# A change to a kernel

A Trainium2 kernel in raw Bass. Each change is traced through the code before it is run; then its result is given, and at the end why.

## The inputs

From the reference program:

~~~python
D_MODEL = 1024
BATCH = 1
SEQ = 256
DEPTH = 2
CHUNK = 64
HEAD_DIM = 64
N_MIXERS = 4
HEADS_PER_GROUP = 4
GROUP_W = HEADS_PER_GROUP * HEAD_DIM
D_MIX = N_MIXERS * GROUP_W
Q_BLOCK = 128
SWA_KV_HEADS = 2
SWA_WINDOW_CHUNKS = 2
KV_W_SWA = SWA_KV_HEADS * HEAD_DIM
CHUNK_LEFT = 8
REL_CLIP = 128
ALIBI_MAX_BIAS = 8.0
D_FF_DENSE = 2816
N_EXPERTS = 8
TOP_K = 2
D_FF_EXPERT = 3584
RMS_EPS = 1e-6
COL_SIZES = (GROUP_W, GROUP_W, GROUP_W,
             GROUP_W, KV_W_SWA, KV_W_SWA,
             GROUP_W, GROUP_W, GROUP_W,
             GROUP_W, GROUP_W, GROUP_W, HEADS_PER_GROUP)
IN_COLS = sum(COL_SIZES)
kernel_name = "hybrid_chunk_causal_parallel_heads_moe"
_drawn_inputs = setup_inputs
def setup_inputs(seed: int = 0) -> dict:
    key = jax.random.key(seed)
    ks = jax.random.split(key, 20)
    n_dense = (DEPTH + 1) // 2
    n_moe = DEPTH // 2
    nrm = jax.random.normal
    f32 = jnp.float32
    return {
        "x": nrm(ks[0], (BATCH, SEQ, D_MODEL), f32),
        "g_mix": 1.0 + 0.02 * nrm(ks[1], (DEPTH, D_MODEL), f32),
        "w_in": nrm(ks[2], (DEPTH, D_MODEL, IN_COLS), f32) * D_MODEL ** -0.5,
        "b_f": jnp.linspace(2.0, 6.0, HEADS_PER_GROUP, dtype=f32)[None, :] + 0.1 * nrm(ks[3], (DEPTH, HEADS_PER_GROUP), f32),
        "g_q": 1.0 + 0.02 * nrm(ks[4], (DEPTH, 3, HEAD_DIM), f32),
        "g_k": 1.0 + 0.02 * nrm(ks[5], (DEPTH, 3, HEAD_DIM), f32),
        "swa_sinks": 0.5 * nrm(ks[6], (DEPTH, HEADS_PER_GROUP), f32),
        "rel_bias": 0.5 * nrm(ks[7], (DEPTH, HEADS_PER_GROUP, 2 * REL_CLIP + 1), f32),
        "g_out": 1.0 + 0.02 * nrm(ks[8], (DEPTH, N_MIXERS, GROUP_W), f32),
        "w_out": nrm(ks[9], (DEPTH, D_MIX, D_MODEL), f32) * D_MIX ** -0.5,
        "g_ffn": 1.0 + 0.02 * nrm(ks[10], (DEPTH, D_MODEL), f32),
        "w_ff_gate": nrm(ks[11], (n_dense, D_MODEL, D_FF_DENSE), f32) * D_MODEL ** -0.5,
        "w_ff_up": nrm(ks[12], (n_dense, D_MODEL, D_FF_DENSE), f32) * D_MODEL ** -0.5,
        "w_ff_down": nrm(ks[13], (n_dense, D_FF_DENSE, D_MODEL), f32) * D_FF_DENSE ** -0.5,
        "w_router": nrm(ks[14], (n_moe, D_MODEL, N_EXPERTS), f32) * D_MODEL ** -0.5,
        "w_exp_gate": nrm(ks[15], (n_moe, N_EXPERTS, D_MODEL, D_FF_EXPERT), f32) * D_MODEL ** -0.5,
        "w_exp_up": nrm(ks[16], (n_moe, N_EXPERTS, D_MODEL, D_FF_EXPERT), f32) * D_MODEL ** -0.5,
        "w_exp_down": nrm(ks[17], (n_moe, N_EXPERTS, D_FF_EXPERT, D_MODEL), f32) * D_FF_EXPERT ** -0.5,
    }
def setup_inputs(seed=0):
    import zlib
    import numpy as np
    out = dict(_drawn_inputs(seed))
    spreads = {}
    factors = {'g_q': 2.763, 'swa_sinks': 4.963}
    for name, (base, spread) in spreads.items():
        noise = np.random.default_rng([zlib.crc32(name.encode()), seed]).standard_normal(out[name].shape)
        drawn = base * np.exp(spread * noise) if base else spread * noise
        out[name] = __import__('jax').numpy.asarray(drawn.astype(out[name].dtype))
    for name, factor in factors.items():
        out[name] = (out[name] * factor).astype(out[name].dtype)
    return out
~~~

## The kernel

This version passes the check below. Parts that the changes do not touch are left out, as marked.

~~~python
from contextlib import ExitStack
import numpy as np
import concourse.bass as bass
from concourse import mybir
ALU = mybir.AluOpType
ACT = mybir.ActivationFunctionType
AX = mybir.AxisListType
F32 = mybir.dt.float32
F32R = mybir.dt.float32r
I32 = mybir.dt.int32
ds = bass.ds
P = 128
T = 256
NT = T // P
D = 1024
KD = D // P
L = 2
H = 4
HD = 64
GW = H * HD
EPS = 1e-6
SCALE = HD ** -0.5
NEG = -1e30
FD = 2816
FE = 3584
E = 8
# ... lines 27 to 29 left out
SC = 3 * P
ORDER = ["D", "A", "C", "B"]
COL0 = {"A": 0, "B": 768, "C": 1280, "D": 2048}
COLS = {"A": 768, "B": 512, "C": 768, "D": 772}
# ... lines 34 to 51 left out
FT = 512
QUARTERS = 4
# ... lines 54 to 65 left out
PUNIT = {unit: n for n, unit in enumerate(PROJECTIONS)}
ALL_PROJECTED = {g: max(n for (group, _), n in PUNIT.items() if group == g) for g in ORDER}
NPU = len(PUNIT)
NPF = NPU + 2
SUSE = {n: i for i, n in enumerate(["Dsum", "D", "Az", "Aw", "C", "B", "out"])}
NSU = len(SUSE)
C_ID, C_UP, C_NEGLOW = 0, 128, 128 + 257
# ... lines 73 to 78 left out
C_ALL = C_TOK + NT
G_MIX, G_FFN, G_OUT, G_Q, G_K = 0, L * KD, 2 * L * KD, 3 * L * KD, 3 * L * KD + 3 * L
G_ALL = G_K + 3 * L
NORMED = {(g, u): n for n, (g, u) in enumerate((g, u) for g in ORDER if g != "A" for u in range(2))}
SOFT = [g for g in ORDER if g != "A"]
FIRST_OUT = [("D", 0), ("A", 0)]
# ... lines 85 to 91 stand in the diff
    c[:, C_ID:C_ID + P] = p == np.arange(P)[None]
# ... lines 93 to 109 left out
def trunk(nc, x_in, g_mix, w_in, b_f, g_q, g_k, swa_sinks, rel_bias, g_out, w_out, g_ffn,
          w_ff_gate, w_ff_up, w_ff_down, w_router, w_exp_gate, w_exp_up, w_exp_down, consts, out):
    with ExitStack() as ctx:
        def sb(name, shape, dt=F32):
            return ctx.enter_context(nc.sbuf_tensor(name, shape, dt))
        def sem(name):
            return ctx.enter_context(nc.semaphore(name))
# ... lines 117 to 127 left out
        xs = sb("xs", [P, NT, D])
        hT, hT_r = sb_both("hT", [P, KD, T])
        con = sb("con", [P, C_ALL])
        gT = sb("gT", [P, G_ALL])
        qkT, qkT_r = sb_both("qkT", [P, 2, 4, T])
        vbuf, vbuf_r = sb_both("vbuf", [P, 2, NT, GW])
        stage, stage_r = sb_both("stage", [P, NT, 512])
        sq = sb("sq", [P, 512])
        obuf = sb("obuf", [P, NT, GW])
        osq = sb("osq", [P, NT, GW])
        grow = osq[0:G_ALL, NT - 1, GW - P:GW]
# ... lines 139 to 148 left out
        nsink = sb("nsink", [P, L, NT, H])
        wr = sb("wr", [P, KD, E])
# ... lines 151 to 157 stand in the diff
        sso = sb("sso", [P, NT])
        ro0 = sb("ro0", [P, NT])
        ro = sb("ro", [P, NT])
        fraw = sb("fraw", [P, NT, H])
# ... lines 162 to 175 left out
        mask = sb("mask", [P, NT, E])
        gates = sb("gates", [P, NT, E])
        slot = sb("slot", [P, NT, E])
        m1 = sb("m1", [P, NT])
        m2 = sb("m2", [P, NT])
        r1 = sb("r1", [P, NT])
        dm = sb("dm", [P, NT])
# ... lines 183 to 186 left out
        most = sb("most", [P, 1])
        cmax = sb("cmax", [P, 1], I32)
        ps = ctx.enter_context(nc.psum_tensor("ps", [P, 8, 512], F32))
# ... lines 190 to 209 left out
        xel_r = [slots(qf_r, 1), slots(hf_r, 1)]
# ... lines 211 to 216 stand in the diff
        hh_r = vbuf_r[:].rearrange("p a b c -> p a (b c)")
        hl_r = stage_r
        hid = [sq[:], obuf[:].rearrange("p a b -> p (a b)")]
        def win(l, g):
            return wmem[:, WIN[l][g]:WIN[l][g] + KD * COLS[g]].rearrange("p (k c) -> p k c", k=KD)
        def unit(u, k=KD, cols=FT):
            return wmem[:, u * UNIT:u * UNIT + k * cols].rearrange("p (k c) -> p k c", k=k)
        wo = wmem[:, 6 * UNIT:8 * UNIT].rearrange("p (k c) -> p k c", k=KD)
# ... lines 225 to 231 stand in the diff
        s_wd = [sem("w_in_D_second_half_loaded"), sem("w_in_D_values_loaded")]
        s_wo = [sem(f"w_out_{i}_loaded") for i in range(2)]
        s_raw = [[sem(f"set_{i}_{kind}_loaded") for kind in ("gate", "up", "down")] for i in range(2)]
        hi_ready = [sem(f"high_{kind}_ready") for kind in ("gate", "up", "down")]
        lo_ready = [sem(f"low_{kind}_ready") for kind in ("gate", "up", "down")]
# ... lines 237 to 242 left out
        gains_T = sem("gains_transposed")
        gains = sem("gains_ready")
        ssx_ready = sem("x_squares_summed")
        rx_part = sem("x_mean_ready")
        rx_ready = sem("x_rstd_ready")
        xs_ready = sem("x_scaled")
# ... lines 249 to 251 left out
        pr_free = [sem(f"projection_bank_{b}_read") for b in range(2)]
        sc_full = sem("scores_done")
        sc_free = sem("scores_read")
        sq_ready = sem("qk_squared")
# ... lines 256 to 275 left out
        u_full = sem("ffn_up_done")
        silu_ready = sem("ffn_silu_ready")
        h_ready = sem("ffn_hidden_ready")
# ... lines 279 to 284 left out
        x_added = sem("ffn_added")
        all_high = sem("ffn_in_high_again")
        all_low = sem("ffn_in_low_again")
        r_pe = sem("router_pe_step")
        r_dve = sem("router_dve_step")
# ... lines 290 to 311 left out
        def emptied(eng, l, name):
            n = FILL[name]
            eng.wait_ge(tr_free[n % 2], l * (NFILL // 2) + n // 2 + 1)
        def bank(name):
            return ps[:, 6 + FILL[name] % 2, :]
        def pbank(m):
            return ps[:, m % 2, :]
        DENSE_STEPS = FD // FT + 1
# ... lines 320 to 372 left out
        def scale_qk(eng, l, gi, g, t):
# ... lines 374 to 380 left out
            for b0, b1, s in ((0, 2, sq_), (2, nb, sk_)):
                dst = qkT[:, gi % 2, b0:b1, t * P:(t + 1) * P]
                src = bank((g, "qk", t))[:, b0 * P:b1 * P].rearrange("p (b c) -> p b c", c=P)
# ... lines 384 to 392 left out
        def _(sp):
# ... lines 394 to 405 stand in the diff
            def load_up(w, l, i, kind, f0, cols=FT):
                sp.dma_start(unit(SETS[l][i][kind], KD, cols), w[:, ds(f0, cols)].rearrange("(k p) c -> p k c", p=P)) \
                    .then_inc(s_raw[i][kind], 16)
            def load_down(w, l, i, f0, rows=FT):
                sp.dma_start(unit(SETS[l][i][2], rows // P, D), w[ds(f0, rows), :].rearrange("(k p) c -> p k c", p=P)) \
                    .then_inc(s_raw[i][2], 16)
# ... lines 412 to 427 stand in the diff
            sp.dma_start(bfr[:].rearrange("p l h -> p (l h)"),
                         bass.AP(tensor=b_f.tensor, offset=b_f.offset, ap=[[0, P], [1, L * H]])).then_inc(s_small, 16)
# ... lines 430 to 464 left out
            first_steps(0, *dense, FT // 2)
            for s in range(2, DENSE_STEPS):
# ... lines 467 to 473 stand in the diff
            load_w_in(1, "A")
            load_table(1)
            load_w_in(1, "C")
            sp.wait_ge(d_full, 2 * DENSE_STEPS)
# ... lines 478 to 497 left out
        def _(pe):
            ident = con[:, C_ID:C_ID + P]
            up = con[:, C_UP:C_UP + 257]
            neglow = con[:, C_NEGLOW:C_NEGLOW + 256]
            def open_fill(l, name):
                n = FILL[name]
                if n >= 2:
# ... lines 505 to 517 stand in the diff
                m = PUNIT[g, u]
# ... lines 519 to 525 stand in the diff
                        pe.wait_ge(s_win[g], 16 * (l + 1))
# ... lines 527 to 532 stand in the diff
                        mm = pe.matmul(pbank(m)[:, 0:cols], hT[:, k, t * P:(t + 1) * P], win(l, g)[:, k, c0:c0 + cols],
                                       start=(k == 0), stop=(k == KD - 1))
# ... lines 535 to 625 left out
            def out_project(l, t, g, kk):
# ... lines 627 to 637 left out
                for half in range(2):
                    mm = pe.matmul(ps[:, 2 * t + half, :], oT[:, t, k * P:(k + 1) * P], wo[:, k, half * 512:(half + 1) * 512],
                                   start=first, stop=last)
                    if last and t == 0:
# ... lines 642 to 653 stand in the diff
# ... lines 654 to 713 left out
# ... lines 714 to 724 stand in the diff
                emptied(pe, l, ("y", 2))
                emptied(pe, l, ("y", 3))
# ... lines 727 to 739 left out
            def transposes(bufs, cols, done, count):
                pe.wait_ge(h_ready, done)
                for b in range(cols // P):
                    mm = pe.transpose(ps[:, 2 * bufs, b * P:(b + 1) * P], hid[bufs][:, b * P:(b + 1) * P], ident)
                mm.then_inc(t_full, count)
            def down(l, i, step, bufs, t, cols, done, count, first=False, part_of=None):
                hi, lo = weight(HIGH[l][2], 2, cols), weight(SETS[l][i][2], 2, cols)
                pe.wait_ge(hl_ready, done)
                blocks = cols // P
                for b in part_of or range(blocks):
                    hhb, hlb = [a[:, bufs, b * P:(b + 1) * P] for a in (hh_r, hl_r)]
                    for half in range(2):
                        part = b * QUARTERS // blocks + (half if blocks < QUARTERS else 0)
                        if t == 0 and (half == 0 or blocks < QUARTERS):
                            pe.wait_ge(lo_ready[2], step * QUARTERS + (part + 1))
                        o, c = ps[:, YB[t] + half, :], slice(half * 512, (half + 1) * 512)
                        pe.matmul(o, hhb, hi[:, b, c], start=(first and b == 0), stop=False, skip_group_check=True)
                        pe.matmul(o, hhb, lo[:, b, c], start=False, stop=False, skip_group_check=True)
                        mm = pe.matmul(o, hlb, hi[:, b, c], start=False, stop=(b == blocks - 1), skip_group_check=True)
                if not part_of or blocks - 1 in part_of:
                    mm.then_inc(d_full, count)
            def all_tokens(l, n, first_step, use, parity):
                src = (xh_r, hT_r)
                def one(s, i, step, use_, _):
# ... lines 764 to 775 left out
                    gate_up(l, i, step, 0, src, 0, cols, 1)
                    if s:
# ... lines 778 to 819 stand in the diff
# ... lines 820 to 916 left out
        def _(act):
            def norm_read(l, name, i):
                y = name == "y"
                parts = y and l == 0
                t = i // 2
                filled(act, l, (name, i))
                for b in range(4):
                    k = 4 * (i % 2) + b
                    c = (G_FFN if y else G_MIX) + l * KD + k
                    ins = act.activation((xh_r if parts else hT)[:, k, t * P:(t + 1) * P],
                                         bank((name, i))[:, b * P:(b + 1) * P], ACT.Copy, scale=gT[:, c:c + 1])
                ins.then_inc(xh_ready if parts else tr_free[1], 1)
            def norm_square(l, name, t):
                y = name == "y"
                if y and t == 0:
                    act.wait_ge(pr_free[0], (l + 1) * (NPF // 2))
                    act.wait_ge(pr_free[1], (l + 1) * (NPF // 2))
                elif y:
                    act.wait_ge(sc_free, (l + 1) * NSU)
                elif l:
                    act.wait_ge(x_added, 2 * (t + 1))
                else:
                    act.wait_ge(s_x[t], 16)
                act.activation(squares[y][t], x[:, t, :], ACT.Square, accum_out=ssx[:, t:t + 1]).then_inc(ssx_ready, 1)
            def read_values(l, g, u):
                gi, m = ORDER.index(g), PUNIT[g, u]
# ... lines 943 to 951 stand in the diff
                cols = 384 if g == "B" else 512
# ... lines 953 to 959 stand in the diff
                act.wait_ge(f_act, 3 * l + 1)
                act.activation(fe[:], fa[:], ACT.Exp, scale=-1.0).then_inc(f_act, 1)
# ... lines 962 to 965 left out
            def softmax(l, g, h):
                if h == 0:
                    act.wait_ge(m_ready, 3 * l + SOFT.index(g) + 1)
                for t in range(NT):
                    c0, c1 = (0, P) if t == 0 else (P, SC)
# ... lines 971 to 993 left out
            def read_oT(l, g):
                filled(act, l, (g, "oT"))
                for kk in range(2):
                    k = 2 * CAT[g] + kk
                    c = G_OUT + l * 8 + k
                    ins = act.activation(oT[:, :, k * P:(k + 1) * P],
                                         bank((g, "oT"))[:, kk * T:(kk + 1) * T].rearrange("p (a c) -> p a c", a=NT),
# ... lines 1001 to 1017 stand in the diff
# ... lines 1018 to 1044 left out
                square_unit(l, "B", 1)
# ... lines 1046 to 1053 stand in the diff
                softmax(l, "B", 1)
# ... lines 1055 to 1058 left out
                read_oT(l, "C")
# ... lines 1060 to 1074 stand in the diff
                    act.wait_ge(g_full, step * 2 + 2)
                elif not first:
                    act.wait_ge((g_full, u_full, d_full)[kind], step * 2)
                for q in range(QUARTERS):
                    act.activation(quarter_r(HIGH[l][0 if last else kind], q, cols), quarter(SETS[l][i][kind], q, cols),
                                   ACT.Copy).then_inc(hi_ready[kind], 1)
            def first_high(l, kind):
# ... lines 1082 to 1111 stand in the diff
                for k in range(KD):
# ... lines 1113 to 1115 left out
                    act.activation(xeh_r[e % 2][:, k, :], ps[:, 4 + k // 4, (k % 4) * P:(k % 4 + 1) * P], ACT.Copy,
                                   scale=gT[:, c:c + 1]).then_inc(gx_act, 1)
# ... lines 1118 to 1163 left out
        def _(pool):
# ... lines 1165 to 1168 left out
            def rstd(mean, total, scale, out_, part, ready, value):
                pool.tensor_scalar(mean, total, scale, EPS, ALU.mult, ALU.add).then_inc(part, 1)
                pool.wait_ge(part, value)
                n = mean.shape[-1]
                pool.tensor_tensor(out_, mean, mhalf[:, 0:n], ALU.pow).then_inc(ready, 1)
            def norm(l, name):
                n = 2 * l + (name == "y")
                for t in range(NT):
# ... lines 1177 to 1183 stand in the diff
                pool.wait_ge(ssq_ready, n + 1)
                rstd(rq0[:, u, 0:k], ssq[:, u, 0:k], 1.0 / HD, rq[:, u, 0:k], rq_part, rq_ready, n + 1)
# ... lines 1186 to 1212 left out
            def attention(l):
# ... lines 1214 to 1227 left out
                norm(l, "y")
# ... lines 1229 to 1235 stand in the diff
                pool.wait_ge(idx_ready, e)
# ... lines 1237 to 1245 left out
            for t in range(NT):
# ... lines 1247 to 1249 left out
                for j in range(2):
                    pool.indirect_dma_start(xs[:, j, :], None, kept, bass.IndirectOffsetOnAxis(ap=spot[:, j, t:t + 1], axis=0)) \
                        .then_inc(s_pick, 16)
# ... lines 1253 to 1261 stand in the diff
                    for i in parts:
# ... lines 1263 to 1272 left out
                for i in parts:
                    t = i // 2
                    filled(dve, l, (name, i))
                    dve.tensor_tensor(hT[:, 0:4, t * P:(t + 1) * P], bank((name, i)).rearrange("p (b c) -> p b c", c=P),
                                      spread(gT[:, c0:c0 + 4], 4, P), ALU.mult).then_inc(tr_free[0], 1)
            def spread(ap, n, width):
                return ap.unsqueeze(2).broadcast_to([P, n, width])
            def copy_unit(l, u):
# ... lines 1281 to 1287 stand in the diff
                dve.wait_ge(sq_ready, n + 1)
                dve.tensor_reduce(ssq[:, u, 0:k], sq[:, 0:k * HD].rearrange("p (h c) -> p h c", c=HD), AX.X, ALU.add) \
                    .then_inc(ssq_ready, 1)
            def scale_unit(l, g, u):
                gi, m = ORDER.index(g), PUNIT[g, u]
                n = NORMED[g, u] + l * len(NORMED)
# ... lines 1294 to 1318 stand in the diff
                dve.tensor_tensor(fu[:], fraw[:], bfr[:, l:l + 1, :].broadcast_to([P, NT, H]), ALU.add).then_inc(f_dve, 1)
                dve.wait_ge(f_dve, 3 * l + 1)
                dve.tensor_scalar(fr[:], fu[:], -1.0, 0.0, ALU.mult, ALU.max).then_inc(f_dve, 1)
# ... lines 1322 to 1402 left out
            def add_out(l, t):
                if t:
                    dve.wait_ge(sc_full, (l + 1) * NSU)
                for half in range(2):
                    if not t:
                        dve.wait_ge(pr_full, l * NPF + NPU + half + 1)
                    xt = x[:, t, half * 512:(half + 1) * 512]
                    ins = dve.tensor_tensor(xt, ps[:, 2 * t + half, :], xt, ALU.add)
                    if not t:
                        ins.then_inc(pr_free[half], 1)
                if t:
                    ins.then_inc(sc_free, 1)
            def attention(l):
                if not l:
                    norm_read(l, "x", (0, 2))
# ... lines 1418 to 1423 stand in the diff
                forget_logits(l)
# ... lines 1425 to 1461 left out
                group_squares(l, "C")
# ... lines 1463 to 1470 stand in the diff
                group_squares(l, "B")
                group_scale(l, "B")
# ... lines 1473 to 1490 stand in the diff
            def stick_mask(l):
                m = con[:, C_AMASK:C_AMASK + SC].unsqueeze(1).broadcast_to([P, H, SC])
                dve.wait_ge(a_sp, 2 * l + 1)
                dve.tensor_tensor(L2s[l], L2s[l], m, ALU.mult).then_inc(a_sp, 1)
# ... lines 1495 to 1499 left out
            def low(l, i, kind, step, cols=FT, last=False):
                for q in range(QUARTERS):
                    dve.wait_ge(hi_ready[kind], step * QUARTERS + (q + 1))
                    u = SETS[l][i][kind]
                    dve.tensor_tensor(quarter_r(u, q, cols), quarter(u, q, cols),
                                      quarter_r(HIGH[l][0 if last else kind], q, cols), ALU.subtract).then_inc(lo_ready[kind], 1)
            def hidden(bufs, done, count, cols):
                dve.wait_ge(silu_ready, done)
# ... lines 1508 to 1513 stand in the diff
                                  ALU.subtract).then_inc(hl_ready, count)
# ... lines 1515 to 1526 stand in the diff
            def select(e):
# ... lines 1528 to 1534 left out
            routed = [0]
            def done(ins):
                routed[0] += 1
                ins.then_inc(r_dve, 1)
                dve.wait_ge(r_dve, routed[0])
            def largest_two(t):
# ... lines 1541 to 1554 left out
                                              op0=ALU.is_equal, op1=ALU.add))
# ... lines 1556 to 1562 stand in the diff
                dve.wait_ge(r_act, 1)
# ... lines 1564 to 1570 left out
# ... lines 1571 to 1594 stand in the diff
                dve.wait_ge(d_full, 2 * DENSE_STEPS - 1 + t)
# ... lines 1596 to 1602 stand in the diff
# ... lines 1603 to 1605 left out
            def places():
                rev = con[:, C_REV:C_REV + E].unsqueeze(1).broadcast_to([P, NT, E])
                count = [0]
                def done(ins):
                    count[0] += 1
                    ins.then_inc(pos_step, 1)
                    dve.wait_ge(pos_step, count[0])
# ... lines 1613 to 1730 left out
~~~

## The check

Each version is built for the chip and then run in the instruction-level simulator with its race detector on. The run must end, and the outputs must be finite and agree with the reference within bounds. A version can fail by a data race, a semaphore race, a deadlock, NaN or inf, wrong values, a read of memory that it has not written, or a refusal by the build. The simulator fills memory that was never written with NaN and refuses most reads of bytes that still belong to an earlier tile. The race detector takes semaphore waits and drains, with what follows from them, as order. Queue order serves between TensorE's matmuls and transposes, except in the row-tile case below; on another engine it does not order a compute instruction's write after an earlier compute instruction's read, whatever the distance. It also counts as data races, when nothing orders them, two engines on one PSUM bank and 32-partition quadrant, reads included; two matmuls from different row tiles of one tiling mode into one bank and quadrant; and two Pool instructions in which different Q7 cores both read or both write the same 16 partitions, the cores being counted from each operand's start partition. A wait on an engine's compute instruction covers its earlier compute instructions. Most reads of SBUF or PSUM bytes last written under another tensor's name are refused, padding included.

## Change 1, to the kernel above

~~~diff
--- before.py
+++ after.py
@@ -85,7 +85,7 @@
 LAST_OUT = [("B", 1), ("B", 1)]
 EXPS = {"D": 0, "A": H, "C": H + 1, "B": 2 * H + 1}
 NEXP = 3 * H + 1
-R_MASK, R_DIFF, R_COUNT, R_ALL = (9, 19), 20, 23, 30
+R_MASK, R_COUNT, R_DIFF, R_ALL = (9, 19), 22, 24, 31
 def shape_constants():
     c = np.zeros((P, C_ALL), np.float32)
     p = np.arange(P)[:, None]
@@ -151,7 +151,7 @@
         mhalf = sb("mhalf", [P, 8])
         ssx = sb("ssx", [P, NT])
         rx0 = sb("rx0", [P, NT])
-        rx = sb("rx", [P, NT])
+        rx = sb("rx", [P, 2 * L, NT])
         ssq = sb("ssq", [P, 2, 8])
         rq0 = sb("rq0", [P, 2, 8])
         rq = sb("rq", [P, 2, 8])
@@ -211,6 +211,8 @@
         osf = osq[:].rearrange("p a b -> p (a b)")
         sel = osf[:, 0:T].rearrange("p (a t) -> p a t", t=P)
         selg = osf[:, T:2 * T].rearrange("p (a t) -> p a t", t=P)
+        order = [ps[:, 0, 4 * E:5 * E], ps[:, 0, 8 * E:9 * E]]
+        total = ps[:, 0, 9 * E:10 * E]
         back = con[:, C_ALIBI:C_ALIBI + T]
         rows = con[:, C_ALIBI + T:C_ALIBI + T + D]
         ye = con[:, C_AMASK:C_AMASK + D]
@@ -225,7 +227,8 @@
         s_x = [sem(f"x_{t}_loaded") for t in range(NT)]
         s_id = sem("identity_loaded")
         s_con = sem("consts_loaded")
-        s_gain = sem("gain_rows_loaded")
+        s_gmix = sem("mix_gain_rows_loaded")
+        s_gain = sem("other_gain_rows_loaded")
         s_small = sem("biases_loaded")
         s_wr = sem("w_router_loaded")
         s_win = {g: sem(f"w_in_{g}_loaded") for g in ORDER}
@@ -394,12 +397,12 @@
             def load_w_in(l, g):
                 sp.dma_start(win(l, g), w_in[l, :, COL0[g]:COL0[g] + COLS[g]].rearrange("(k p) c -> p k c", p=P)) \
                     .then_inc(s_win[g], 16)
-            def load_w_in_d(l):
-                for k0, k1, c0, c1, done in ((0, 4, 0, 2 * GW, s_win["D"]), (4, KD, 0, 2 * GW, s_wd[0]),
-                                             (0, KD, 2 * GW, COLS["D"], s_wd[1])):
-                    sp.dma_start(win(l, "D")[:, k0:k1, c0:c1],
-                                 w_in[l, k0 * P:k1 * P, COL0["D"] + c0:COL0["D"] + c1].rearrange("(k p) c -> p k c", p=P)) \
-                        .then_inc(done, 16)
+            def load_w_in_d(l, part):
+                k0, k1, c0, c1, done = ((0, 4, 0, 2 * GW, s_win["D"]), (4, KD, 0, 2 * GW, s_wd[0]),
+                                        (0, KD, 2 * GW, COLS["D"], s_wd[1]))[part]
+                sp.dma_start(win(l, "D")[:, k0:k1, c0:c1],
+                             w_in[l, k0 * P:k1 * P, COL0["D"] + c0:COL0["D"] + c1].rearrange("(k p) c -> p k c", p=P)) \
+                    .then_inc(done, 16)
             def load_w_out(l, i):
                 sp.dma_start(wo[:, 4 * i:4 * i + 4, :],
                              w_out[l, 512 * i:512 * (i + 1), :].rearrange("(k p) c -> p k c", p=P)).then_inc(s_wo[i], 16)
@@ -412,16 +415,21 @@
             def load_table(l):
                 sp.wait_ge(s_ext, 16)
                 sp.dma_start(hankels[l], table_rows(l)).then_inc(s_tabc[l], 16)
-            for t in range(NT):
+            def load_x(t):
                 sp.dma_start(x[:, t, :], x_in[0, t * P:(t + 1) * P, :]).then_inc(s_x[t], 16)
+            def twice(rows):
+                return bass.AP(tensor=rows.tensor, offset=rows.offset, ap=[[HD, 3 * L], [0, 2], [1, HD]])
+            load_x(0)
             sp.dma_start(con[:, 0:P], consts[:, 0:P]).then_inc(s_id, 16)
-            sp.dma_start(grow[G_MIX:G_FFN, :], g_mix.rearrange("l (k c) -> (l k) c", c=P)).then_inc(s_gain, 16)
+            sp.dma_start(grow[G_MIX:G_FFN, :], g_mix.rearrange("l (k c) -> (l k) c", c=P)).then_inc(s_gmix, 16)
+            load_w_in_d(0, 0)
+            load_x(1)
+            load_w_in_d(0, 1)
+            load_w_in_d(0, 2)
             sp.dma_start(grow[G_FFN:G_OUT, :], g_ffn.rearrange("l (k c) -> (l k) c", c=P)).then_inc(s_gain, 16)
             sp.dma_start(grow[G_OUT:G_Q, :], g_out.rearrange("l g (k c) -> (l g k) c", c=P)).then_inc(s_gain, 16)
-            for half in range(2):
-                sp.dma_start(grow[G_Q:G_K, half * HD:(half + 1) * HD], g_q.rearrange("l i c -> (l i) c")).then_inc(s_gain, 16)
-                sp.dma_start(grow[G_K:G_ALL, half * HD:(half + 1) * HD], g_k.rearrange("l i c -> (l i) c")).then_inc(s_gain, 16)
-            load_w_in_d(0)
+            sp.dma_start(grow[G_Q:G_K, :].rearrange("p (a c) -> p a c", c=HD), twice(g_q)).then_inc(s_gain, 16)
+            sp.dma_start(grow[G_K:G_ALL, :].rearrange("p (a c) -> p a c", c=HD), twice(g_k)).then_inc(s_gain, 16)
             sp.dma_start(ext_rows[:, 0:RB - 1], rel_bias.rearrange("l h c -> (l h) c")[:, 1:RB]).then_inc(s_rel, 16)
             load_w_in(0, "A")
             sp.dma_start(con[:, P:C_ALL], consts[:, P:C_ALL]).then_inc(s_con, 16)
@@ -467,7 +475,8 @@
                 step(0, s % 2, (0, 1, 2), dense, s * FT - FT // 2, s)
             for done in (g_full, u_full, d_full):
                 sp.wait_ge(done, 2 * (DENSE_STEPS - 1))
-            load_w_in_d(1)
+            for part in range(3):
+                load_w_in_d(1, part)
             load_w_in(1, "B")
             sp.wait_ge(g_full, 2 * DENSE_STEPS)
             sp.wait_ge(u_full, 2 * DENSE_STEPS)
@@ -505,13 +514,19 @@
                     pe.wait_ge(tr_free[n % 2], l * (NFILL // 2) + n // 2)
             def norm(l, name, parts=range(4)):
                 for i in parts:
-                    t = i // 2
-                    if i % 2 == 0:
-                        pe.wait_ge(xs_ready, 2 * (2 * l + (name == "y")) + t + 1)
+                    t, half = i // 2, i % 2
+                    if name == "x" and l == 0:
+                        pe.wait_ge(s_x[t], 16)
+                    elif name == "x":
+                        pe.wait_ge(x_added, i + 1)
+                    elif t == 0:
+                        pe.wait_ge(pr_free[half], (l + 1) * (NPF // 2))
+                    else:
+                        pe.wait_ge(sc_free, (l + 1) * NSU)
                     open_fill(l, (name, i))
                     for b in range(4):
-                        k = 4 * (i % 2) + b
-                        mm = pe.transpose(bank((name, i))[:, b * P:(b + 1) * P], xs[:, t, k * P:(k + 1) * P], ident)
+                        k = 4 * half + b
+                        mm = pe.transpose(bank((name, i))[:, b * P:(b + 1) * P], x[:, t, k * P:(k + 1) * P], ident)
                     mm.then_inc(tr_full, 1)
             def project(l, g, u, halves=(0, 1)):
                 c0, cols, t = UNITS[g][u]
@@ -519,7 +534,6 @@
                 if 0 in halves:
                     if m < NT:
                         emptied(pe, l, ("x", 2 * m))
-                        emptied(pe, l, ("x", 2 * m + 1))
                     if m >= 2:
                         pe.wait_ge(pr_free[m % 2], l * (NPF // 2) + m // 2)
                     if u == 0:
@@ -527,6 +541,8 @@
                     if u == 2 and g == "D":
                         pe.wait_ge(s_wd[1], 16 * (l + 1))
                 for half in halves:
+                    if half and m < NT:
+                        emptied(pe, l, ("x", 2 * m + 1))
                     if half and u == 0 and g == "D":
                         pe.wait_ge(s_wd[0], 16 * (l + 1))
                     for k in range(4 * half, 4 * half + 4):
@@ -642,12 +658,24 @@
                         mm.then_inc(pr_full, 1)
                 if last and t == 1:
                     mm.then_inc(sc_full, 1)
+            def logits(t):
+                if t == 0:
+                    pe.wait_ge(s_wr, 16)
+                    emptied(pe, 1, ("y", 0))
+                    emptied(pe, 1, ("y", 1))
+                for k in range(KD):
+                    mm = pe.matmul(ps[:, t, 0:E], hT[:, k, t * P:(t + 1) * P], wr[:, k, :], start=(k == 0), stop=(k == KD - 1))
+                mm.then_inc(r_pe, 1)
             def attention(l):
-                norm(l, "x", (0, 1))
+                if l == 0:
+                    norm(l, "x", (0, 1))
                 project(l, "D", 0, (0,))
                 norm(l, "x", (2, 3))
                 project(l, "D", 0, (1,))
                 project(l, "D", 1)
+                if l == 0:
+                    pe.wait_ge(s_gain, 16 * 4)
+                    pe.transpose(ps[:, 2, 0:G_ALL], grow, con[0:G_ALL, C_ID:C_ID + G_ALL]).then_inc(gains_T, 1)
                 project(l, "A", 0)
                 qk_transposes(l, "D", 0)
                 qk_transposes(l, "D", 1)
@@ -714,11 +742,14 @@
                 out_project(l, 0, "B", 0)
                 out_project(l, 0, "B", 1)
                 out_project(l, 1, "A", 1)
+                norm(l, "y", (0, 1))
                 out_project(l, 1, "B", 0)
+                if l:
+                    logits(0)
                 out_project(l, 1, "B", 1)
-                norm(l, "y", (0, 1))
-                emptied(pe, l, ("y", 0))
-                emptied(pe, l, ("y", 1))
+                if l == 0:
+                    emptied(pe, l, ("y", 0))
+                    emptied(pe, l, ("y", 1))
             def second_norm(l):
                 norm(l, "y", (2, 3))
             def second_ready(l):
@@ -778,42 +809,46 @@
                         down(l, 1 - i, step - 1, 1, 1, hidden_cols(s - 1, l == 0), step * 2, 1, first=(s == 1))
                     transposes(0, cols, step * 2 + 1, 1)
                     gate_up(l, i, step, 1, src, 1, cols, 1)
+                    if l == 0 and s == n - 1:
+                        down(l, i, step, 0, 0, cols, step * 2 + 1, 1, part_of=(0, 1))
+                        transposes(1, cols, step * 2 + 2, 1)
+                        down(l, i, step, 0, 0, cols, step * 2 + 1, 1, part_of=(2, 3))
+                        down(l, i, step, 1, 1, cols, step * 2 + 2, 1, part_of=(0, 1))
+                        norm(1, "x", (0, 1))
+                        down(l, i, step, 1, 1, cols, step * 2 + 2, 1, part_of=(2, 3))
+                        return
                     down(l, i, step, 0, 0, cols, step * 2 + 1, 1, first=(s == 0))
                     transposes(1, cols, step * 2 + 2, 1)
                 steps(pe, one, n, first_step, use, parity)
-                down(l, (parity + n - 1) % 2, first_step + (n - 1), 1, 1, FT, first_step * 2 + 2 * n, 1)
+                if l:
+                    down(l, (parity + n - 1) % 2, first_step + (n - 1), 1, 1, FT, first_step * 2 + 2 * n, 1)
             pe.wait_ge(s_id, 16)
-            pe.wait_ge(s_gain, 16 * 7)
-            pe.transpose(ps[:, 0, 0:G_ALL], grow, con[0:G_ALL, C_ID:C_ID + G_ALL]).then_inc(gains_T, 1)
+            pe.wait_ge(s_gmix, 16)
+            pe.transpose(ps[:, 0, 0:G_FFN], grow[0:G_FFN, :], con[0:G_FFN, C_ID:C_ID + G_FFN]).then_inc(gains_T, 1)
             attention(0)
             all_tokens(0, DENSE_STEPS, 0, 0, 0)
             attention(1)
-            pe.wait_ge(s_wr, 16)
             every = up[:, P + 1:2 * P + 1]
-            def logits(t):
-                for k in range(KD):
-                    mm = pe.matmul(ps[:, t, 0:E], hT[:, k, t * P:(t + 1) * P], wr[:, k, :], start=(k == 0), stop=(k == KD - 1))
-                mm.then_inc(r_pe, 1)
             def first_gather(half, t):
+                pe.wait_ge(xs_ready, t + 1)
                 pe.wait_ge(sel_first, t + 1)
                 for b in range(4):
                     mm = pe.matmul(ps[:, 4 + half, b * P:(b + 1) * P], xs[:, t, (4 * half + b) * P:(4 * half + b + 1) * P],
                                    sel[:, t, :], start=(t == 0 and b == 0), stop=(t == NT - 1), skip_group_check=True)
                 if t == NT - 1:
                     mm.then_inc(gx_full, 1)
-            logits(0)
             pe.wait_ge(r_dve, R_MASK[0])
-            pe.matmul(ps[:, 2, 0:E], up[:, 1:P + 1], mask[:, 0, :], start=True, stop=True).then_inc(r_pe, 1)
-            pe.matmul(ps[:, 3, 0:2 * E].rearrange("p (a e) -> p a e", e=E), every, mask[:, 0:1, :].broadcast_to([P, 2, E]),
-                      start=True, stop=False, skip_group_check=True)
+            pe.matmul(order[0], up[:, 1:P + 1], mask[:, 0, :], start=True, stop=True).then_inc(r_pe, 1)
+            pe.matmul(ps[:, 0, 8 * E:10 * E].rearrange("p (a e) -> p a e", e=E), every,
+                      mask[:, 0:1, :].broadcast_to([P, 2, E]), start=True, stop=False, skip_group_check=True)
             second_norm(1)
             first_gather(0, 0)
             second_ready(1)
             logits(1)
             first_gather(1, 0)
             pe.wait_ge(r_dve, R_MASK[1])
-            pe.matmul(ps[:, 3, 0:E], up[:, 1:P + 1], mask[:, 1, :], start=False, stop=True, skip_group_check=True)
-            pe.matmul(ps[:, 3, E:2 * E], every, mask[:, 1, :], start=False, stop=True, skip_group_check=True).then_inc(r_pe, 1)
+            pe.matmul(order[1], up[:, 1:P + 1], mask[:, 1, :], start=False, stop=True, skip_group_check=True)
+            pe.matmul(total, every, mask[:, 1, :], start=False, stop=True, skip_group_check=True).then_inc(r_pe, 1)
             first_gather(0, 1)
             first_gather(1, 1)
             def index(e):
@@ -943,9 +978,10 @@
                 act.wait_ge(pr_full, l * NPF + m + 1)
                 if gi >= 2:
                     filled(act, l, (ORDER[gi - 2], "o"))
+                scale = rx[:, 2 * l, u - 2:u - 1]
                 if g == "D":
-                    act.activation(fraw[:, u - 2, :], pbank(m)[:, GW:GW + H], ACT.Copy)
-                act.activation(vbuf[:, gi % 2, u - 2, :], pbank(m)[:, 0:GW], ACT.Copy).then_inc(pr_free[m % 2], 1)
+                    act.activation(fraw[:, u - 2, :], pbank(m)[:, GW:GW + H], ACT.Copy, scale=scale)
+                act.activation(vbuf[:, gi % 2, u - 2, :], pbank(m)[:, 0:GW], ACT.Copy, scale=scale).then_inc(pr_free[m % 2], 1)
             def square_unit(l, g, u):
                 m = PUNIT[g, u]
                 act.wait_ge(pr_full, l * NPF + m + 1)
@@ -953,7 +989,9 @@
                 n = NORMED[g, u] + l * len(NORMED)
                 if n:
                     act.wait_ge(ssq_ready, n)
-                act.activation(sq[:, 0:cols], pbank(m)[:, 0:cols], ACT.Square).then_inc(sq_ready, 1)
+                if g == "D":
+                    act.wait_ge(rx_ready, NT * 2 * l + u + 1)
+                act.activation(sq[:, 0:cols], pbank(m)[:, 0:cols], ACT.Square, scale=rx[:, 2 * l, u:u + 1]).then_inc(sq_ready, 1)
             def forget(l):
                 act.wait_ge(f_dve, 3 * l + 1)
                 act.activation(fa[:], fu[:], ACT.Abs).then_inc(f_act, 1)
@@ -1001,17 +1039,12 @@
                                          ACT.Copy, scale=gT[:, c:c + 1])
                 ins.then_inc(tr_free[FILL[g, "oT"] % 2], 1)
             def attention(l):
+                norm_square(l, "x", 0)
                 if l == 0:
-                    for t in range(NT):
-                        norm_square(l, "x", t)
                     act.wait_ge(gains, 1)
-                    for t in range(NT):
-                        norm_read(l, "x", 2 * t + 1)
-                else:
-                    norm_square(l, "x", 0)
-                    norm_read(l, "x", 1)
-                    norm_square(l, "x", 1)
-                    norm_read(l, "x", 3)
+                norm_read(l, "x", 1)
+                norm_square(l, "x", 1)
+                norm_read(l, "x", 3)
                 square_unit(l, "D", 0)
                 square_unit(l, "D", 1)
                 read_qk(l, "D")
@@ -1046,8 +1079,7 @@
                 read_p(l, "C", 3)
                 read_values(l, "C", 3)
                 read_qk(l, "B")
-                if l == 0:
-                    first_high(l, 1)
+                first_high(l, 1)
                 read_oT(l, "A")
                 first_high(l, 0)
                 softmax(l, "B", 0)
@@ -1060,15 +1092,17 @@
                 read_p(l, "B", 3)
                 read_oT(l, "B")
                 if l == 0:
-                    norm_square(l, "y", 0)
                     norm_read(l, "y", 0)
                     norm_read(l, "y", 1)
-                    norm_square(l, "y", 1)
+                    norm_square(l, "y", 0)
                     norm_read(l, "y", 2)
                     norm_read(l, "y", 3)
+                    norm_square(l, "y", 1)
                 else:
                     norm_square(l, "y", 0)
                     norm_read(l, "y", 1)
+                    norm_square(l, "y", 1)
+                    norm_read(l, "y", 3)
             def high(l, i, kind, step, use, cols=FT, first=False, last=False):
                 act.wait_ge(s_raw[i][kind], (use + 1) * 16)
                 if last:
@@ -1082,30 +1116,28 @@
                 act.wait_ge(pr_full, l * NPF + max(ALL_PROJECTED["B"], ALL_PROJECTED["C"]) + 1)
                 act.wait_ge(s_tabm, l + 1)
                 high(l, 0, kind, l * DENSE_STEPS, l * (DENSE_STEPS // 2), hidden_cols(0, l == 0), first=True)
-            def silu(bufs, done, count, cols):
+            def silu(bufs, done, count, cols, scale=1.0):
                 act.wait_ge(g_full, done)
-                act.activation(hid[bufs][:, 0:cols], ps[:, 2 * bufs, 0:cols], ACT.Silu).then_inc(silu_ready, count)
+                act.activation(hid[bufs][:, 0:cols], ps[:, 2 * bufs, 0:cols], ACT.Silu, scale=scale).then_inc(silu_ready, count)
             def hidden_high(bufs, done, count, cols):
                 act.wait_ge(t_full, done)
                 act.activation(hh_r[:, bufs, 0:cols], ps[:, 2 * bufs, 0:cols], ACT.Copy).then_inc(hh_ready, count)
             def all_tokens(l, n, first_step, use, parity):
                 def one(s, i, step, use_, loop):
                     cols = hidden_cols(s, l == 0)
-                    silu(0, step * 2 + 1, 1, cols)
+                    act.wait_ge(rx_ready, NT * (2 * l + 2))
+                    silu(0, step * 2 + 1, 1, cols, rx[:, 2 * l + 1, 0:1])
                     high(l, i, 2, step, use_, cols, first=(s == 0 and l == 0))
                     hidden_high(0, step * 2 + 1, 1, cols)
                     after = hidden_cols(s + 1, l == 0)
                     unless_last(act, s, n, loop, lambda: high(l, 1 - i, 0, step + 1, use_ + i, after))
-                    silu(1, step * 2 + 2, 1, cols)
+                    silu(1, step * 2 + 2, 1, cols, rx[:, 2 * l + 1, 1:2])
                     unless_last(act, s, n, loop, lambda: high(l, 1 - i, 1, step + 1, use_ + i, after))
                     hidden_high(1, step * 2 + 2, 1, cols)
                 steps(act, one, n, first_step, use, parity)
             attention(0)
             all_tokens(0, DENSE_STEPS, 0, 0, 0)
             attention(1)
-            norm_square(1, "y", 1)
-            high(1, 0, 1, DENSE_STEPS, DENSE_STEPS // 2)
-            norm_read(1, "y", 3)
             act.wait_ge(r_dve, R_DIFF)
             act.activation(em[:], dm[:], ACT.Exp).then_inc(r_act, 1)
             def gather_high(e):
@@ -1177,7 +1209,7 @@
                     pool.wait_ge(ssx_ready, NT * n + t + 1)
                     if not n:
                         pool.wait_ge(rx_part, 1)
-                    rstd(rx0[:, t:t + 1], ssx[:, t:t + 1], 1.0 / D, rx[:, t:t + 1], rx_part, rx_ready, NT * n + t + 2)
+                    rstd(rx0[:, t:t + 1], ssx[:, t:t + 1], 1.0 / D, rx[:, n, t:t + 1], rx_part, rx_ready, NT * n + t + 2)
             def unit_rstd(l, g, u):
                 n = NORMED[g, u] + l * len(NORMED)
                 k = 6 if g == "B" else 8
@@ -1229,7 +1261,7 @@
             for l in range(L):
                 attention(l)
             for t in range(NT):
-                pool.wait_ge(xs_ready, 2 * (2 * L - 1) + t + 1)
+                pool.wait_ge(xs_ready, t + 1)
                 pool.dma_start(normed[t * P:(t + 1) * P, :], xs[:, t, :]).then_inc(s_norm, 16)
             pool.wait_ge(s_norm, 16 * NT)
             for e in range(1, E):
@@ -1253,9 +1285,9 @@
             pool.wait_ge(s_pick, 16 * 2 * NT)
         @block.vector
         def _(dve):
-            def norm_scale(l, name, t):
-                dve.wait_ge(rx_ready, NT * (2 * l + (name == "y")) + t + 1)
-                dve.tensor_scalar(xs[:, t, :], x[:, t, :], rx[:, t:t + 1], None, ALU.mult).then_inc(xs_ready, 1)
+            def router_rows(t):
+                dve.wait_ge(rx_ready, NT * (2 * L - 1) + t + 1)
+                dve.tensor_scalar(xs[:, t, :], x[:, t, :], rx[:, 2 * L - 1, t:t + 1], None, ALU.mult).then_inc(xs_ready, 1)
             def norm_read(l, name, parts):
                 c0 = (G_FFN if name == "y" else G_MIX) + l * KD
                 if name == "y" and l == 0:
@@ -1281,7 +1313,7 @@
                 m = PUNIT["A", u]
                 dve.wait_ge(pr_full, l * NPF + m + 1)
                 filled(dve, l, ("D", "qk", u))
-                dve.tensor_copy(stage[:, u, :], pbank(m)[:, :]).then_inc(pr_free[m % 2], 1)
+                dve.tensor_scalar(stage[:, u, :], pbank(m)[:, :], rx[:, 2 * l, u:u + 1], None, ALU.mult).then_inc(pr_free[m % 2], 1)
             def sum_squares(l, g, u):
                 n = NORMED[g, u] + l * len(NORMED)
                 k = 6 if g == "B" else 8
@@ -1294,25 +1326,28 @@
                 if gi:
                     filled(dve, l, (ORDER[gi - 1], "qk", u))
                 dve.wait_ge(rq_ready, n + 1)
+                scale = rx[:, 2 * l, u:u + 1]
+                def scaled(dst, src, heads, count):
+                    return dve.scalar_tensor_tensor(out=dst, in0=src, scalar=scale, in1=spread(rq[:, u, heads:heads + count], count, HD),
+                                                    op0=ALU.mult, op1=ALU.mult)
                 if g == "B":
                     for half in range(2):
                         src = pbank(m)[:, half * P:(half + 1) * P].rearrange("p (b c) -> p b c", c=HD)
                         dst = stage[:, u, 0:2 * P].rearrange("p (b a c) -> p b a c", b=2, a=2)[:, :, half, :]
-                        dve.tensor_tensor(dst, src, spread(rq[:, u, 2 * half:2 * half + 2], 2, HD), ALU.mult)
-                    dve.tensor_tensor(stage[:, u, 2 * P:3 * P].rearrange("p (h c) -> p h c", c=HD),
-                                      pbank(m)[:, 2 * P:3 * P].rearrange("p (h c) -> p h c", c=HD),
-                                      spread(rq[:, u, 4:6], 2, HD), ALU.mult)
+                        scaled(dst, src, 2 * half, 2)
+                    scaled(stage[:, u, 2 * P:3 * P].rearrange("p (h c) -> p h c", c=HD),
+                           pbank(m)[:, 2 * P:3 * P].rearrange("p (h c) -> p h c", c=HD), 4, 2)
                     filled(dve, l, (ORDER[gi - 2], "o"))
-                    dve.tensor_copy(vbuf[:, gi % 2, u, 0:P], pbank(m)[:, 3 * P:4 * P]).then_inc(pr_free[m % 2], 1)
+                    dve.tensor_scalar(vbuf[:, gi % 2, u, 0:P], pbank(m)[:, 3 * P:4 * P], scale, None, ALU.mult) \
+                        .then_inc(pr_free[m % 2], 1)
                 else:
-                    dve.tensor_tensor(stage[:, u, :].rearrange("p (h c) -> p h c", c=HD),
-                                      pbank(m)[:, :].rearrange("p (h c) -> p h c", c=HD),
-                                      spread(rq[:, u, :], 8, HD), ALU.mult).then_inc(pr_free[m % 2], 1)
+                    scaled(stage[:, u, :].rearrange("p (h c) -> p h c", c=HD), pbank(m)[:, :].rearrange("p (h c) -> p h c", c=HD),
+                           0, 8).then_inc(pr_free[m % 2], 1)
             def forget_logits(l):
                 if not l:
                     dve.wait_ge(s_small, 16 * 3)
                     dve.tensor_scalar(nsink[:], sink[:], -1.0, None, ALU.mult).then_inc(gains, 1)
-                    dve.wait_ge(gains, 3)
+                    dve.wait_ge(gains, 4)
                 for u in (2, 3):
                     m = PUNIT["D", u]
                     dve.wait_ge(pr_free[m % 2], l * (NPF // 2) + m // 2 + 1)
@@ -1418,6 +1453,12 @@
                 sum_squares(l, "D", 0)
                 scale_unit(l, "D", 0)
                 sum_squares(l, "D", 1)
+                if not l:
+                    dve.wait_ge(gains_T, 2)
+                    dve.tensor_copy(gT[:, G_FFN:G_ALL], ps[:, 2, G_FFN:G_ALL]).then_inc(gains, 1)
+                    dve.wait_ge(gains, 2)
+                    dve.tensor_scalar(gT[:, G_Q:G_K], gT[:, G_Q:G_K], SCALE, None, ALU.mult).then_inc(gains, 1)
+                    dve.wait_ge(gains, 3)
                 scale_unit(l, "D", 1)
                 scale_qk(dve, l, 0, "D", 0)
                 copy_unit(l, 0)
@@ -1463,8 +1504,7 @@
                 sink_logits(l)
                 group_scale(l, "C")
                 read_p(l, "B", 0)
-                if l == 0:
-                    low(0, 0, 1, 0)
+                low(l, 0, 1, l * DENSE_STEPS)
                 read_p(l, "B", 2)
                 inverse(l, "B")
                 group_read(l, "B")
@@ -1473,18 +1513,15 @@
                 low(l, 0, 0, l * DENSE_STEPS)
                 if l == 0:
                     add_out(l, 0)
-                    norm_scale(l, "y", 0)
-                    add_out(l, 1)
                     norm_read(l, "y", (0,))
                     norm_read(l, "y", (1,))
-                    norm_scale(l, "y", 1)
+                    add_out(l, 1)
                     norm_read(l, "y", (2,))
                     norm_read(l, "y", (3,))
                 else:
                     add_out(l, 0)
-                    norm_scale(l, "y", 0)
                     norm_read(l, "y", (0,))
-                    add_out(l, 1)
+                    router_rows(0)
             def stick_softplus(l):
                 dve.wait_ge(a_abs, 2 * (l + 1))
                 dve.tensor_tensor(L2s[l], L2s[l], Lbufs[l], ALU.add).then_inc(a_sp, 1)
@@ -1508,6 +1545,11 @@
                 dve.wait_ge(u_full, done)
                 dve.tensor_tensor(hid[bufs][:, 0:cols], ps[:, 2 * bufs + 1, 0:cols], hid[bufs][:, 0:cols], ALU.mult) \
                     .then_inc(h_ready, count)
+            def hidden_scaled(l, t, done, cols):
+                dve.wait_ge(silu_ready, done)
+                dve.wait_ge(u_full, done)
+                dve.scalar_tensor_tensor(out=hid[t][:, 0:cols], in0=ps[:, 2 * t + 1, 0:cols], scalar=rx[:, 2 * l + 1, t:t + 1],
+                                         in1=hid[t][:, 0:cols], op0=ALU.mult, op1=ALU.mult).then_inc(h_ready, 1)
             def hidden_low(bufs, done, count, cols):
                 dve.wait_ge(hh_ready, done)
                 dve.tensor_tensor(hl_r[:, bufs, 0:cols], ps[:, 2 * bufs, 0:cols], hh_r[:, bufs, 0:cols],
@@ -1515,12 +1557,12 @@
             def all_tokens(l, n, first_step, use, parity):
                 def one(s, i, step, use_, loop):
                     cols = hidden_cols(s, l == 0)
-                    hidden(0, step * 2 + 1, 1, cols)
+                    hidden_scaled(l, 0, step * 2 + 1, cols)
                     low(l, i, 2, step, cols)
                     hidden_low(0, step * 2 + 1, 1, cols)
                     after = hidden_cols(s + 1, l == 0)
                     unless_last(dve, s, n, loop, lambda: low(l, 1 - i, 0, step + 1, after))
-                    hidden(1, step * 2 + 2, 1, cols)
+                    hidden_scaled(l, 1, step * 2 + 2, cols)
                     unless_last(dve, s, n, loop, lambda: low(l, 1 - i, 1, step + 1, after))
                     hidden_low(1, step * 2 + 2, 1, cols)
                 steps(dve, one, n, first_step, use, parity)
@@ -1556,7 +1598,7 @@
                 assert routed[0] == R_MASK[t]
             def number(t):
                 dve.wait_ge(r_pe, 2 * t + 2)
-                done(dve.tensor_tensor(slot[:, t, :], ps[:, 2 + t, 0:E], mask[:, t, :], ALU.mult))
+                done(dve.tensor_tensor(slot[:, t, :], order[t], mask[:, t, :], ALU.mult))
                 dve.tensor_scalar(sel[:, t, :], con[:, C_IOTA:C_IOTA + P], slot[:, t, 0:1], None, ALU.is_equal) \
                     .then_inc(sel_first, 1)
             def share_gates():
@@ -1571,24 +1613,21 @@
                 assert routed[0] == R_ALL
             def router():
                 largest_two(0)
-                norm_scale(1, "y", 1)
+                add_out(1, 1)
                 number(0)
                 norm_read(1, "y", (2,))
-                low(1, 0, 1, DENSE_STEPS)
+                router_rows(1)
                 largest_two(1)
-                done(dve.tensor_tensor(dm[:], m2[:], m1[:], ALU.subtract))
-                assert routed[0] == R_DIFF
                 number(1)
-                done(dve.tensor_reduce(most[:], ps[:, 3, E:2 * E], AX.X, ALU.max))
+                done(dve.tensor_reduce(most[:], total, AX.X, ALU.max))
                 done(dve.tensor_copy(cmax[:], most[:]))
                 assert routed[0] == R_COUNT
-            norm_scale(0, "x", 0)
+                done(dve.tensor_tensor(dm[:], m2[:], m1[:], ALU.subtract))
+                done(dve.tensor_tensor(dm[:], dm[:], rx[:, 2 * L - 1, :], ALU.mult))
+                assert routed[0] == R_DIFF
             dve.wait_ge(gains_T, 1)
-            dve.tensor_copy(gT[:], ps[:, 0, 0:G_ALL]).then_inc(gains, 1)
+            dve.tensor_copy(gT[:, 0:G_FFN], ps[:, 0, 0:G_FFN]).then_inc(gains, 1)
             dve.wait_ge(gains, 1)
-            dve.tensor_scalar(gT[:, G_Q:G_K], gT[:, G_Q:G_K], SCALE, None, ALU.mult).then_inc(gains, 1)
-            dve.wait_ge(gains, 2)
-            norm_scale(0, "x", 1)
             attention(0)
             all_tokens(0, DENSE_STEPS, 0, 0, 0)
             for t in range(NT):
@@ -1596,7 +1635,6 @@
                 for half in range(2):
                     xt = x[:, t, half * 512:(half + 1) * 512]
                     dve.tensor_tensor(xt, ps[:, YB[t] + half, :], xt, ALU.add).then_inc(x_added, 1)
-                norm_scale(1, "x", t)
                 norm_read(1, "x", (2 * t,))
             attention(1)
             router()
~~~

### Trace

**Step 1. The hunks in order.**
- Constants: `R_COUNT` 22, `R_DIFF` 24, `R_ALL` 31.
- `rx` becomes `[P, 2 * L, NT]`, 16 more bytes per partition.
- `order[0]` is bank 0 columns 32:40, `order[1]` bank 0 columns 64:72, `total` bank 0 columns 72:80. They were in banks 2 and 3.
- Semaphore `s_gmix` is split from `s_gain`; the SP loads are reordered; g_q and g_k come through a repeated source.
- PE `norm` transposes `x` instead of `xs`, with new waits. `project` waits for x half 1 later.
- `logits` moves up; a second gain transpose goes into bank 2; layer 1's y norm moves up.
- The last dense step is split by `part_of` around `norm(1, "x", (0, 1))`.
- ACT: reads and squares take `scale=rx...`; silu is scaled; norms are reordered; `first_high(l, 1)` runs for both layers.
- Pool: `rx[:, n, t]` is written; `xs_ready` counts t + 1.
- DVE: `router_rows`, `scaled`, `hidden_scaled`, split gT copies, a new router order.

**Step 2. Gains.** G_FFN = 16 and G_ALL = 60. PE waits `s_gmix` 16 and transposes rows 0:16 into bank 0. DVE copies them on `gains_T` 1, then reads x fill 0. The project of D unit 0 into bank 0 waits `emptied(pe, l, ("x", 0))`, whose increment comes from DVE after that copy. Closed. The second transpose reads rows 0:60 after `s_gain` 64. Four DMAs raise it: g_ffn, g_out, g_q, g_k. DVE copies columns 16:60 and waits `gains` 2, 3, then 4 in `forget_logits`; the increments are copy, copy, scale, nsink, which agrees. Does ACT need `gains` 1 only? Its first read is G_MIX, columns 0:16, which the first copy wrote.

**Step 3. Could bank 2 be reused too early?** The first score use is `Dsum`. It needs the forget values, which descend from `forget_logits`, and DVE runs that after the copy. The PE lines for Dsum are left out, so this rests on the data flow.

**Step 4. x fills.** Layer 0 waits `s_x[t]`. Unit D 0 reads k 0..3 after fill 0 and k 4..7 after fill 1 (`if half and m < NT`). Unit D 1 reads after fills 2 and 3. In layer 1, fill i waits `x_added >= i + 1`: 1, 2, 3, 4, each after the matching 512 columns were added. Columns k 4..7 are 512:1024, so the halves match.

**Step 5. Scaling order.** ACT's D squares wait `rx_ready` at 1, 2 for layer 0 and 5, 6 for layer 1. Pool has then written `rx[:, 2l, u]`. DVE's `scaled` follows `sq_ready`, and `copy_unit` comes later on DVE, so both inherit that wait. `hidden_scaled` waits `silu_ready`, and the silu follows `rx_ready` 4. Each `scalar_tensor_tensor` has one PSUM tensor and one SBUF tensor, plus a `[P, 1]` pointer scalar. The Trainium skill's PSUM page allows one PSUM tensor input on VectorE. The linear projection permits the row factor to be applied afterwards.

**Step 6. Last dense step.** There are FD // FT + 1 = 6 steps. At s = 5, cols is 512, so blocks = 4, and parts (0,1) and (2,3) cover them. `d_full` rises to 11 after t = 0's second part; DVE waits 12 - 1 + 0 = 11 and adds both halves. PE then meets `x_added` 1 and 2 with t = 1's first parts issued, then finishes to `d_full` 12, which DVE awaits for t = 1. DVE's pending `hidden_low(1)` needs only the transposes already issued. There is no cycle. Does fill bank 6 or 7 overlap the open accumulation? `YB` is left out. The old order let these fills start after t = 0's add while DVE was still adding t = 1, so that passing schedule requires t = 0 in banks 6 and 7. Fill 0 then waits the read of bank 6 and fill 1 the read of bank 7.

**Step 7. y norm, layer 1.** PE waits `pr_free[half]` at 2 * (NPF // 2), which `add_out(1, 0)` supplies after the t = 0 projection. Fills y0 and y1 follow. `logits(0)` waits for both to be emptied; DVE reads y0 and ACT reads y1 before ACT blocks on `sc_free`. PE then finishes out_project t = 1 and raises `sc_full`. DVE does `largest_two(0)`, then `add_out(1, 1)`, which frees ACT's square of t = 1. No cycle. Bank 0 was read by `add_out(1, 0)` before logits wrote it. Before `largest_two(0)`, `router_rows(0)` waits `rx_ready` 7, reachable through ACT's square of y0.

**Step 8. Router counts.** `largest_two(0)` ends at 9, `number(0)` at 10, `largest_two(1)` at 19, `number(1)` at 20, most at 21, cmax at 22, two dm steps at 23 and 24. The constants agree. Positive scaling leaves the top two unchanged, and dm is multiplied by `rx[:, 3, :]`.

**Step 9. Bits in bank 0.** `order[0]` is written with start=True. The 16-column write at 64:80 with start=True clears the bank's bits, but not data. `logits(1)` goes to bank 1. The later start=False writes to 64:72 and 72:80 therefore accumulate. Values hold.

**Step 10. Who reads bank 0 while PE writes it?** After `r_dve` 9, PE issues:
- `pe.matmul(order[0], ...).then_inc(r_pe, 1)`, which makes `r_pe` 2 (`logits(0)` made 1);
- `pe.matmul(ps[:, 0, 8 * E:10 * E]...)`, with no increment.

DVE's `number(0)` does `dve.wait_ge(r_pe, 2 * t + 2)`, that is 2, then reads `order[0]`, bank 0 columns 32:40. The second matmul comes after the increment, so the wait does not cover it. Does DVE hold another later PE wait? `add_out(1, 1)` waits `sc_full`, raised by out_project, which precedes both matmuls. Does PE wait on DVE between the two matmuls? Only `r_dve` 9 precedes both, while `number(0)` produces 10. Nothing orders them in either direction. The two accesses share bank 0 and all four quadrants. The columns are disjoint, but the Trainium skill's PSUM page says disjoint columns of a bank still collide, reads included. In the old code the read was in bank 2 and the unguarded write in bank 3, which kept them apart.

**Step 11. The rest of that area.** `number(1)` waits `r_pe` 4, carried by the last `total` matmul, so it is covered. The matmuls for mask 1 wait `r_dve` 19, after `number(0)`'s read at 10. `first_gather` waits `xs_ready` t + 1 from `router_rows`. The layer 1 `first_high(l, 1)` depends on SP load lines partly left out; no finding there.

**Step 12. Weighing.** One fault stands: the 16-column matmul into bank 0 against DVE's read of `order[0]`. The missing order is structural, so a happens-before detector should report it whatever the timing. Values, deadlock and build show nothing ahead of it. The forecast is a data race on PSUM bank 0 in the router.

Verdict before the run: it fails with a data race (chance of passing: 5 in 100).

### Result

The version failed with a data race.

~~~text
PsumBankConflict: PSUM bank conflict (core 0): DVE READ(ps) and the earlier PE WRITE(ps) both use PSUM bank 0, partitions 0-31, and nothing orders them: the earlier instruction is PE instruction #1604 and engine DVE is only synchronized with PE instructions through #1603.
Prior Instruction I-2460 :  PE Matmult out=[dt.float32@ps_set+64:[[4096, 128], [1, 16]]] in=[dt.float32@mask_set:[[16, 128], [0, 2], [1, 8]], dt.float32@con_set+257:[[3851, 128], [1, 128]]] start_tensor_calc=True stop_tensor_calc=False tile_size=(128, 128) tile_position=(0, 0) 
Current Instruction I-12792 : DVE TensorTensor wait:S[router_pe_step]>=2 out=[dt.float32@slot_set:[[16, 128], [1, 8]]] in=[dt.float32@ps_set+32:[[4096, 128], [1, 8]], dt.float32@mask_set:[[16, 128], [1, 8]]] op=AluOpType.mult  update:S[router_dve_step]++1
~~~

## Trying a fix

Step 10 found this fault. PE #1604 is the 16-column matmul at `ps_set+64`; #1603 is the `order[0]` matmul that raises `router_pe_step` to 2. DVE's wait for 2 therefore leaves #1604 unordered against its read at `ps_set+32`. The increment must come from the later matmul, which covers both.

~~~diff
--- before.py
+++ after.py
@@ -839,7 +839,7 @@
                     mm.then_inc(gx_full, 1)
             pe.wait_ge(r_dve, R_MASK[0])
-            pe.matmul(order[0], up[:, 1:P + 1], mask[:, 0, :], start=True, stop=True).then_inc(r_pe, 1)
+            pe.matmul(order[0], up[:, 1:P + 1], mask[:, 0, :], start=True, stop=True)
             pe.matmul(ps[:, 0, 8 * E:10 * E].rearrange("p (a e) -> p a e", e=E), every,
-                      mask[:, 0:1, :].broadcast_to([P, 2, E]), start=True, stop=False, skip_group_check=True)
+                      mask[:, 0:1, :].broadcast_to([P, 2, E]), start=True, stop=False, skip_group_check=True).then_inc(r_pe, 1)
             second_norm(1)
             first_gather(0, 0)
~~~

The wait for `r_pe` 2 now covers both writes to bank 0, and the next writes there wait for `r_dve` 19, after the read. The count stays the same, and the second matmul needs nothing new from DVE, so no cycle appears. Its start flag clears bits but keeps the data of `order[0]`. The remaining risk is a later fault in left-out code that this race hid, such as buffer reuse after the reordered norms. Chance of passing: 80 in 100.

The patched version passed the check.

The patched version passed the check, so the simulator found no later fault behind this one; it was not run on a chip. The patch cures the fault. `number(0)` gives up its overlap with the 16-column matmul, and the change's bank layout stays. "The increment must come from the later matmul" is too strong: a different bank for that write would also part the two accesses. `number(1)` needs no mending, since its increment already sits on the last matmul.

## Why change 1 failed

The deciding rule is in the message and on the Trainium skill's PSUM page: two engines on one bank and quadrant conflict, even at disjoint columns. Before the change the read was in bank 2 and the write that followed in bank 3, so the same increment was enough.

A chip is exposed too: by that page an overlap raises `PSUM_COLLISION` and mostly gives the reader wrong data. Whether these two overlap in time there is not run.

The trace in hindsight. The forecast was right, and for the right cause. Step 10 decided it, naming both instructions, the value 2 and the old banks.

Step 1 is false in "16 more bytes per partition": `[P, NT]` is 8 bytes and `[P, 2 * L, NT]` is 32, so the growth is 24. Nothing rested on it.

Steps 3 and 6 leaned on left-out lines: the Dsum code, and `YB`, inferred from the passing order. Step 11 left the layer 1 `first_high(l, 1)` loads open. The patched version changes none of these and passed the check, so in the simulator none of them is a fault.

To carry over. When a change moves PSUM results into a shared bank, check that every access by another engine to that bank and quadrant is ordered against the read, not only the matmul that makes the columns read: each is either covered by what the reader waits for, or itself waits for the read.
